# A change to a kernel

A Trainium2 kernel in Tile. Each change is traced through the code before it is run; then its result is given, and at the end why.

## The inputs

From the reference program:

~~~python
D_MODEL = 1024
BATCH = 1
SEQ = 1024
DEPTH = 1
N_MEM = 256
EPS = 1e-6
S5_WIDTH = D_MODEL // 2
S5_GROUP = 16
S5_GROUPS = S5_WIDTH // S5_GROUP
S5_STATE = 64
DT_MIN = 1e-3
DT_MAX = 1e-1
M_WIDTH = D_MODEL // 2
M_HEADS = 4
M_HEAD_DIM = M_WIDTH // M_HEADS
M_CONV = 4
M_CHUNK = 128
X_HEADS = 4
X_HEAD_DIM = D_MODEL // X_HEADS
D_FF = ((8 * D_MODEL // 3 + 255) // 256) * 256
FFN_CONV = 3
IN_WIDTHS = (S5_WIDTH, M_WIDTH, M_WIDTH, M_WIDTH, M_WIDTH, M_HEADS, M_HEADS, 2 * D_MODEL)
IN_WIDTH = sum(IN_WIDTHS)
kernel_name = "hybrid_s5_mlstm_gated_xattn_convffn"
~~~

The reference program's inputs, by name, type and shape:

~~~text
x: float32 [1, 1024, 1024]
mem: float32 [1, 256, 1024]
mix_norm_g: float32 [1, 1024]
w_in: float32 [1, 1024, 4616]
s5_lam_re: float32 [1, 32, 64]
s5_lam_im: float32 [1, 32, 64]
s5_b_re: float32 [1, 32, 64, 16]
s5_b_im: float32 [1, 32, 64, 16]
s5_c_re: float32 [1, 32, 16, 64]
s5_c_im: float32 [1, 32, 16, 64]
s5_d: float32 [1, 32, 16]
s5_log_dt: float32 [1, 32]
s5_w_glu: float32 [1, 512, 512]
s5_b_glu: float32 [1, 512]
m_conv_w: float32 [1, 4, 1024]
m_conv_b: float32 [1, 1024]
m_b_i: float32 [1, 4]
m_b_f: float32 [1, 4]
m_norm_g: float32 [1, 512]
w_br_s5: float32 [1, 512, 1024]
w_br_m: float32 [1, 512, 1024]
b_gate: float32 [1, 2048]
w_out: float32 [1, 1024, 1024]
x_norm_g: float32 [1, 1024]
mem_norm_g: float32 [1, 1024]
x_wq: float32 [1, 1024, 1024]
x_wkv: float32 [1, 1024, 2048]
x_wo: float32 [1, 1024, 1024]
f_norm_g: float32 [1, 1024]
f_w_up: float32 [1, 1024, 5632]
f_conv_w: float32 [1, 3, 5632]
f_conv_b: float32 [1, 5632]
f_w_down: float32 [1, 2816, 1024]
final_norm_g: float32 [1024]
~~~

## The kernel

This version passes the check below. Parts that the changes do not touch are left out, as marked.

~~~python
from contextlib import ExitStack
import math
import concourse.bass as bass
import concourse.tile as tile
from concourse import mybir
from concourse._compat import with_exitstack
from concourse.masks import make_identity
F32 = mybir.dt.float32
F32R = mybir.dt.float32r
I32 = mybir.dt.int32
AF = mybir.ActivationFunctionType
ALU = mybir.AluOpType
AX = mybir.AxisListType
PSUM = bass.MemoryType.PSUM
DRAM = bass.MemoryType.DRAM
P = 128
T = 1024
D = 1024
KD = D // P
NCH = T // P
EPS = 1e-6
MAGIC = 12582912.0
# ... lines 23 to 26 left out
DFF = 2816
NF = DFF // P
NH = 4
GROUPS = 32
CHG = 16
STATES = 64
BLK = 8
NBLK = T // BLK
PAIRS = GROUPS // 2
QP = 4
NS = 34
NX = 10
COLS = {}
# ... lines 40 to 47 left out
NCOLS = _at
def _f32r(v):
    import numpy as np
    b = np.float32(v).view(np.uint32).astype(np.int64)
    b = (b + 0x800) & ~0xFFF
    return float(np.uint32(b).view(np.float32))
# ... lines 54 to 57 left out
def hybrid_layer(ctx: ExitStack, tc: tile.TileContext, a, dbg=None):
    nc = tc.nc
    cp = ctx.enter_context(tc.tile_pool(name="cp", bufs=1))
    sp = ctx.enter_context(tc.tile_pool(name="sp", bufs=1))
    wp = ctx.enter_context(tc.tile_pool(name="wp", bufs=2))
    sm = ctx.enter_context(tc.tile_pool(name="sm", bufs=1))
    pm = ctx.enter_context(tc.tile_pool(name="pm", bufs=1, space=PSUM))
    dr = ctx.enter_context(tc.tile_pool(name="dr", bufs=1, space=DRAM))
    seq = [0]
    def nm(s):
        seq[0] += 1
        return f"{s}_{seq[0]}"
    def S(dt=F32, shape=(P, T)):
        return sp.tile(list(shape), dt, tag="S", bufs=NS, name=nm("S"))
    def X(dt=F32, shape=(P, T)):
        return sp.tile(list(shape), dt, tag="X", bufs=NX, name=nm("X"))
    def psM():
        return pm.tile([P, T], F32, tag="M", bufs=2, name=nm("M"))
    def psA():
        return pm.tile([P, 512], F32, tag="A", bufs=4, name=nm("A"))
    def small(shape, tag, bufs=1, dt=F32):
        return sm.tile(list(shape), dt, tag=tag, bufs=bufs, name=nm(tag))
    def dump(name, t, idx=None):
        if dbg is not None and name in dbg:
            d = dbg[name] if idx is None else dbg[name][idx]
            nc.sync.dma_start(out=d, in_=t)
    V, A, G, PE = nc.vector, nc.scalar, nc.gpsimd, nc.tensor
    cols = cp.tile([P, NCOLS], F32, name="cols")
    A.dma_start(out=cols, in_=a["cols"])
    def col(name, i=0, n=1):
        o, _ = COLS[name]
        return cols[:, o + i : o + i + n]
    ident = cp.tile([P, P], F32, name="ident")
    make_identity(nc, ident)
    ones = cp.tile([P, 1], F32, name="ones")
    G.memset(ones, 1.0)
    mask = cp.tile([P, P], F32, name="mask")
# ... lines 95 to 97 left out
    ctab = cp.tile([P, NBLK], F32, name="ctab")
    G.iota(ctab, pattern=[[1, NBLK]], base=0, channel_multiplier=0,
           allow_small_or_imprecise_dtypes=True)
    halfpi = cp.tile([P, 1], F32, name="halfpi")
    V.memset(halfpi, math.pi / 2)
    mhalf = cp.tile([P, 8], F32, name="mhalf")
    V.memset(mhalf, -0.5)
    def split(hi, lo, src, lo_eng=None):
        A.copy(out=hi, in_=src)
        (lo_eng or V).tensor_tensor(out=lo, in0=src, in1=hi.bitcast(F32), op=ALU.subtract)
    wcount = [0]
    def load_w(src, shape):
        fw = shape[0] * shape[1]
        raw = wp.tile([P, T], F32, tag="WR", name=nm("WR"))[:, :fw]
        nc.sync.dma_start(out=raw.rearrange("p (k n) -> p k n", k=shape[0]), in_=src)
        hi = wp.tile([P, T], F32R, tag="WH", name=nm("WH"))[:, :fw]
        lo = wp.tile([P, T], F32R, tag="WL", name=nm("WL"))[:, :fw]
        wcount[0] += 1
        split(hi, lo, raw, G if wcount[0] % 2 else V)
        return (hi.rearrange("p (k n) -> p k n", k=shape[0]),
                lo.rearrange("p (k n) -> p k n", k=shape[0]))
    def gemm_part(ps, wk, xh, xl, width, first, last):
        wh, wl = wk
        spans = [(s, min(s + 512, width)) for s in range(0, width, 512)]
        for lhsT, rhs, is_first, is_last in ((wh, xh, True, False), (wh, xl, False, False), (wl, xh, False, True)):
            for s, e in spans:
                PE.matmul(ps[:, s:e], lhsT, rhs[:, s:e], start=first and is_first, stop=last and is_last)
    def ntile(src, xs, nk=KD, width=T):
        wh, wl = load_w(src, (nk, P))
        ps = psM()
        for k in range(nk):
            gemm_part(ps, (wh[:, k, :], wl[:, k, :]), xs[k][0], xs[k][1], width, k == 0, k == nk - 1)
        return ps
    def rstd_col(sq, n, out):
        ps = psA()
        ntt = out.shape[1]
        for j in range(ntt):
            PE.matmul(ps[:, j : j + 1], sq[:, j * P : (j + 1) * P], ones[:, 0:1], start=True, stop=True)
        t = small([P, 8], "ms", 2)
        V.tensor_scalar(out=t[:, :ntt], in0=ps[:, :ntt], scalar1=1.0 / n, scalar2=EPS, op0=ALU.mult, op1=ALU.add)
        G.tensor_tensor(out=out, in0=t[:, :ntt], in1=mhalf[:, :ntt], op=ALU.pow)
    def bcast_col(cvec, halves):
        for i, ps in enumerate(halves):
            for j in range(4):
                PE.matmul(ps[:, j * P : (j + 1) * P], cvec[:, 4 * i + j : 4 * i + j + 1].broadcast_to([P, P]),
                          ident, start=True, stop=True)
    def rstd_bc(rcol, out):
        h = [psA(), psA()]
        bcast_col(rcol, h)
        for i in range(2):
            A.copy(out=out[:, 512 * i : 512 * i + 512], in_=h[i])
    def sq_acc(acc, x, first):
        if first:
            A.activation(out=acc, in_=x, func=AF.Square)
        else:
            t = X()
            A.activation(out=t, in_=x, func=AF.Square)
            V.tensor_tensor(out=acc, in0=acc, in1=t, op=ALU.add)
    def scaled_split(x, g, lo_eng=None):
        hi, lo = S(F32R), S(F32R)
        A.activation(out=hi, in_=x, func=AF.Copy, scale=g)
        V.scalar_tensor_tensor(out=lo, in0=x, scalar=g, in1=hi.bitcast(F32), op0=ALU.mult, op1=ALU.subtract)
        return hi, lo
    hx = []
    sqs = X()
    for k in range(KD):
        xr = X()
        nc.sync.dma_start(out=xr, in_=a["xT"][k])
        hx.append(scaled_split(xr, col("mix_g", k)))
        sq_acc(sqs, xr, k == 0)
    r1 = cp.tile([P, 8], F32, name="r1")
    rstd_col(sqs, D, r1)
    rb = S()
    rstd_bc(r1, rb)
    u_tiles = []
    Ud = dr.tile([512, BLK, NBLK], F32, name="Ud")
    Kd = dr.tile([GROUPS, CHG, 7 * CHG + P], F32, name="Kd")
    for j in range(4):
        ps = ntile(a["w_in"][j], hx)
        u = S()
        V.tensor_tensor(out=u.rearrange("p (s c) -> p c s", s=BLK), in0=ps.rearrange("p (c s) -> p c s", s=BLK),
                        in1=rb.rearrange("p (c s) -> p c s", s=BLK), op=ALU.mult)
        nc.sync.dma_start(out=Ud[j * P : (j + 1) * P].rearrange("p s c -> p (s c)"), in_=u)
        u_tiles.append(u)
        dump("u", u, j)
    n16 = 2 * PAIRS
    def sv(i, tile_, w=PAIRS):
        return tile_[:, i * PAIRS : i * PAIRS + w]
    def acc_exp(dst, x, w, tmp):
        n, r, p_, s_, ib = tmp
        V.tensor_scalar(out=x, in0=x, scalar1=-104.0, scalar2=89.0, op0=ALU.max, op1=ALU.min)
        V.tensor_scalar(out=n, in0=x, scalar1=LOG2E, scalar2=MAGIC, op0=ALU.mult, op1=ALU.add)
        V.tensor_scalar_add(n, n, -MAGIC)
        V.scalar_tensor_tensor(out=r, in0=n, scalar=-LN2_HI, in1=x, op0=ALU.mult, op1=ALU.add)
        V.scalar_tensor_tensor(out=r, in0=n, scalar=-LN2_LO, in1=r, op0=ALU.mult, op1=ALU.add)
        V.tensor_scalar_mul(p_, r, 1.0 / 5040)
        for c in (1.0 / 720, 1.0 / 120, 1.0 / 24, 1.0 / 6, 0.5, 1.0):
            V.scalar_tensor_tensor(out=p_, in0=p_, scalar=c, in1=r, op0=ALU.add, op1=ALU.mult)
        V.tensor_scalar_add(p_, p_, 1.0)
        V.tensor_scalar(out=s_, in0=n, scalar1=0.5, scalar2=MAGIC, op0=ALU.mult, op1=ALU.add)
        V.tensor_scalar_add(s_, s_, -MAGIC)
        V.tensor_tensor(out=n, in0=n, in1=s_, op=ALU.subtract)
        V.tensor_scalar(out=ib, in0=n, scalar1=127.0, scalar2=8388608.0, op0=ALU.add, op1=ALU.mult)
        V.tensor_tensor(out=p_, in0=p_, in1=ib.bitcast(F32), op=ALU.mult)
        V.tensor_scalar(out=ib, in0=s_, scalar1=127.0, scalar2=8388608.0, op0=ALU.add, op1=ALU.mult)
        V.tensor_tensor(out=dst, in0=p_, in1=ib.bitcast(F32), op=ALU.mult)
    def frac(dst, src, tmp):
        V.tensor_scalar(out=tmp, in0=src, scalar1=MAGIC, scalar2=-MAGIC, op0=ALU.add, op1=ALU.add)
        V.tensor_tensor(out=dst, in0=src, in1=tmp, op=ALU.subtract)
    def sincos(cos_out, sin_out, f, t1, t2, t3):
        A.activation(out=t1, in_=f, func=AF.Sin, scale=math.pi)
        A.activation(out=t2, in_=f, func=AF.Abs)
        A.activation(out=t2, in_=t2, func=AF.Sin, scale=-math.pi, bias=halfpi)
        V.scalar_tensor_tensor(out=sin_out, in0=t1, scalar=2.0, in1=t2, op0=ALU.mult, op1=ALU.mult)
        V.tensor_tensor(out=t3, in0=t1, in1=t1, op=ALU.mult)
        V.tensor_scalar(out=cos_out, in0=t3, scalar1=-2.0, scalar2=1.0, op0=ALU.mult, op1=ALU.add)
    BC = S()
    A.dma_start(out=BC, in_=a["s5_bc"])
    bcv = BC.rearrange("p (x q h) -> p x q h", x=4, q=PAIRS)
    tau_hi = small([P, PAIRS], "tau_hi")
    tau_lo = small([P, PAIRS], "tau_lo")
    rho = small([P, PAIRS], "rho")
    pw = S()[:, : 27 * PAIRS].rearrange("p (x j q) -> p x j q", x=3, j=9)
    tm = X()
    tmi = small([P, 2 * PAIRS], "tmi", 1, I32)
    lr, li = col("lam_re", 0, PAIRS), col("lam_im", 0, PAIRS)
    def tv(i, w=PAIRS):
        return tm[:, i * 2 * PAIRS : i * 2 * PAIRS + w]
    dt = tv(0)
    V.tensor_copy(out=tv(1), in_=col("log_dt", 0, PAIRS))
    acc_exp(dt, tv(1), PAIRS, (tv(2), tv(3), tv(4), tv(5), tmi[:, :PAIRS]))
    ex = tv(1, 2 * PAIRS)
    th = tv(6)
    V.tensor_tensor(out=ex[:, :PAIRS], in0=lr, in1=dt, op=ALU.mult)
    V.tensor_scalar_mul(ex[:, PAIRS:], ex[:, :PAIRS], float(BLK))
    V.tensor_tensor(out=th, in0=li, in1=dt, op=ALU.mult)
    mg = tv(7, 2 * PAIRS)
    acc_exp(mg, ex, 2 * PAIRS, (tv(2, 32), tv(3, 32), tv(4, 32), tv(5, 32), tmi))
    V.tensor_copy(out=rho, in_=mg[:, PAIRS:])
    thh = small([P, PAIRS], "thh", 1, F32R)
    V.tensor_copy(out=thh, in_=th)
    thf = thh.bitcast(F32)
    thl = tv(8)
    V.tensor_tensor(out=thl, in0=th, in1=thf, op=ALU.subtract)
# ... lines 242 to 250 left out
        V.tensor_tensor(out=fb, in0=fb, in1=fc, op=ALU.add)
        V.scalar_tensor_tensor(out=fb, in0=thf, scalar=TC3 * m, in1=fb, op0=ALU.mult, op1=ALU.add)
        V.scalar_tensor_tensor(out=fb, in0=thl, scalar=TC2 * m, in1=fb, op0=ALU.mult, op1=ALU.add)
# ... lines 254 to 266 left out
    V.tensor_tensor(out=pw[:, 0, 1, :], in0=mg[:, :PAIRS], in1=cs, op=ALU.mult)
    V.tensor_tensor(out=pw[:, 1, 1, :], in0=mg[:, :PAIRS], in1=sn, op=ALU.mult)
    def cmul(dr_, di_, ar, ai, br, bi, t1, t2, t3, t4, eng=None):
        e = eng or V
        e.tensor_tensor(out=t1, in0=ar, in1=br, op=ALU.mult)
        e.tensor_tensor(out=t2, in0=ai, in1=bi, op=ALU.mult)
        e.tensor_tensor(out=t3, in0=ar, in1=bi, op=ALU.mult)
        e.tensor_tensor(out=t4, in0=ai, in1=br, op=ALU.mult)
        e.tensor_tensor(out=dr_, in0=t1, in1=t2, op=ALU.subtract)
        e.tensor_tensor(out=di_, in0=t3, in1=t4, op=ALU.add)
# ... lines 277 to 288 left out
    V.tensor_tensor(out=c1, in0=lr, in1=lr, op=ALU.mult)
    V.tensor_tensor(out=c2, in0=li, in1=li, op=ALU.mult)
    V.tensor_tensor(out=c1, in0=c1, in1=c2, op=ALU.add)
    V.reciprocal(out=c1, in_=c1)
    V.tensor_tensor(out=c2, in0=am, in1=lr, op=ALU.mult)
    V.tensor_tensor(out=c3, in0=ai, in1=li, op=ALU.mult)
    V.tensor_tensor(out=c2, in0=c2, in1=c3, op=ALU.add)
    V.tensor_tensor(out=c2, in0=c2, in1=c1, op=ALU.mult)
    V.tensor_tensor(out=c3, in0=ai, in1=lr, op=ALU.mult)
    V.tensor_tensor(out=c4, in0=am, in1=li, op=ALU.mult)
    V.tensor_tensor(out=c3, in0=c3, in1=c4, op=ALU.subtract)
    V.tensor_tensor(out=c3, in0=c3, in1=c1, op=ALU.mult)
# ... lines 301 to 308 left out
    y_tiles = []
    def s5_quarter(qi):
# ... lines 311 to 314 left out
        tt = [t_[i // 2][:, (i % 2) * 512 : (i % 2) * 512 + 512] for i in range(4)]
        t4 = [t.rearrange("p (q j h) -> p q j h", q=QP, j=BLK) for t in tt]
        def bco(x, nj):
            return bcv[:, x, q0 : q0 + QP, :].unsqueeze(2).broadcast_to([P, QP, nj, CHG])
        def pwo(x, j0, nj):
            return pw[:, x, j0 : j0 + nj, q0 : q0 + QP].rearrange("p j q -> p q j").unsqueeze(3).broadcast_to([P, QP, nj, CHG])
# ... lines 321 to 346 left out
        A.copy(out=kk, in_=pk[0:32, :])
# ... lines 348 to 360 left out
        for j in range(BLK):
            nc.sync.dma_start(out=xgv[j * CHG : (j + 1) * CHG],
                              in_=Ud[qi * P : (qi + 1) * P, BLK - 1 - j, :].rearrange("(g h) c -> h g c", h=CHG))
            A.dma_start(out=dtv[j * CHG : (j + 1) * CHG],
                        in_=Kd[qi * 8 : qi * 8 + 8, :, j * CHG : j * CHG + P].rearrange("g h k -> h g k"))
        tb_ = X()
        Tr = tb_[:, :512].rearrange("p (q c) -> p q c", q=QP)
        Ti = tb_[:, 512:].rearrange("p (q c) -> p q c", q=QP)
        ta = [X(), X()]
        aa = [ta[i // 2][:, (i % 2) * 512 : (i % 2) * 512 + 512].rearrange("p (q c) -> p q c", q=QP) for i in range(4)]
        cb = ctab.unsqueeze(1).broadcast_to([P, QP, NBLK])
        V.tensor_tensor(out=aa[0], in0=cb, in1=tau_hi[:, q0 : q0 + QP].unsqueeze(2).broadcast_to([P, QP, NBLK]), op=ALU.mult)
        frac(aa[0], aa[0], aa[1])
        V.tensor_tensor(out=aa[1], in0=cb, in1=tau_lo[:, q0 : q0 + QP].unsqueeze(2).broadcast_to([P, QP, NBLK]), op=ALU.mult)
        V.tensor_tensor(out=aa[0], in0=aa[0], in1=aa[1], op=ALU.add)
        sincos(Tr, Ti, aa[0], aa[1], aa[2], aa[3])
        pf = [psA(), psA()]
        for q in range(QP):
            for x in range(2):
                for g in range(2):
                    PE.matmul(pf[x][64 * g : 64 * g + 64, q * P : (q + 1) * P], abtv[:, x, q, 64 * g : 64 * g + 64],
                              xgv[:, 2 * q + g, :], start=True, stop=True)
        pfv = [p.rearrange("p (q c) -> p q c", q=QP) for p in pf]
        gz = X()
# ... lines 385 to 388 left out
        V.tensor_tensor(out=cc[0], in0=Tr, in1=pfv[0], op=ALU.mult)
        V.tensor_tensor(out=cc[1], in0=Ti, in1=pfv[1], op=ALU.mult)
        V.tensor_tensor(out=cc[2], in0=Tr, in1=pfv[1], op=ALU.mult)
        V.tensor_tensor(out=cc[3], in0=Ti, in1=pfv[0], op=ALU.mult)
# ... lines 393 to 402 left out
        L = NBLK - 1
        V.tensor_tensor(out=cc[0], in0=Tr, in1=Gr, op=ALU.mult)
        G.tensor_tensor(out=cc[1], in0=Ti, in1=Gi, op=ALU.mult)
        V.tensor_tensor(out=cc[2], in0=Tr, in1=Gi, op=ALU.mult)
        G.tensor_tensor(out=cc[3], in0=Ti, in1=Gr, op=ALU.mult)
        V.tensor_tensor(out=Sr[:, :, 1:], in0=cc[0][:, :, :L], in1=cc[1][:, :, :L], op=ALU.subtract)
        V.tensor_tensor(out=Si[:, :, 1:], in0=cc[2][:, :, :L], in1=cc[3][:, :, :L], op=ALU.add)
        py = [psA(), psA()]
        for g in range(2):
            rows = slice(64 * g, 64 * g + 64)
            for q in range(QP):
                o = py[g][:, q * P : (q + 1) * P]
                PE.matmul(o, xgv[:, 2 * q + g, :], dtv[:, 2 * q + g, :], start=True, stop=False)
                PE.matmul(o, Sr[rows, q, :], carv[rows, q, 1:9, :].rearrange("p j h -> p (j h)"), start=False, stop=False)
                PE.matmul(o, Si[rows, q, :], caiv[rows, q, 1:9, :].rearrange("p j h -> p (j h)"), start=False, stop=True)
        yt = X()
        ytv = yt.rearrange("p (s q g h) -> p s q g h", s=BLK, q=QP, g=2)
        for g in range(2):
            A.copy(out=ytv[:, :, :, g, :].rearrange("p s q h -> p q s h"),
                   in_=py[g].rearrange("p (q s h) -> p q s h", q=QP, s=BLK))
        u = u_tiles[qi]
        for i in range(2):
            pt = psA()
            for s in range(4):
                PE.transpose(pt[:, s * P : (s + 1) * P], ytv[:, 4 * i + s].rearrange("p q g h -> p (q g h)"), ident)
            uh = u[:, 512 * i : 512 * i + 512]
            V.scalar_tensor_tensor(out=uh, in0=uh, scalar=col("s5_d", qi), in1=pt, op0=ALU.mult, op1=ALU.add)
        y = S()
        A.activation(out=y.rearrange("p (c s) -> p s c", s=BLK), in_=u.rearrange("p (s c) -> p s c", s=BLK),
                     func=AF.Gelu_apprx_tanh)
        y_tiles.append(y)
        dump("y0", y, qi)
    for qi in range(4):
        s5_quarter(qi)
    v_tiles = [S() for _ in range(4)]
    def vview(tt):
        return v_tiles[tt // 2][:, (tt % 2) * 512 : (tt % 2) * 512 + 512]
    wif = small([P, KD, 8], "wif")
    A.dma_start(out=wif, in_=a["w_if"])
    wifh = small([P, KD, 8], "wifh", 1, F32R)
    wifl = small([P, KD, 8], "wifl", 1, F32R)
    split(wifh, wifl, wif)
    gate_if = small([P, 2, NH, NCH], "gate_if")
    for half in range(2):
        wv = []
        for kk_ in range(2):
            raw = wp.tile([P, T], F32, tag="WR", name=nm("WR"))
            nc.sync.dma_start(out=raw.rearrange("p (k n) -> p k n", k=4), in_=a["w_v"][half, kk_])
            hi, lo = S(F32R), S(F32R)
            split(hi, lo, raw)
            wv.append((hi.rearrange("p (k n) -> p k n", k=4), lo.rearrange("p (k n) -> p k n", k=4)))
        for tt in range(NCH):
            ps = psM()
            tok = slice(tt * P, tt * P + P)
            for k in range(KD):
                wh, wl = wv[k // 4][0][:, k % 4, :], wv[k // 4][1][:, k % 4, :]
                xh, xl = hx[k][0][:, tok], hx[k][1][:, tok]
                f, l = k == 0, k == KD - 1
                PE.matmul(ps[:, :256], xh, wh, start=f, stop=False)
                PE.matmul(ps[:, :256], xh, wl, start=False, stop=False)
                PE.matmul(ps[:, :256], xl, wh, start=False, stop=l)
                if half == 0:
                    PE.matmul(ps[:, 512:520], xh, wifh[:, k, :], start=f, stop=False)
                    PE.matmul(ps[:, 512:520], xh, wifl[:, k, :], start=False, stop=False)
                    PE.matmul(ps[:, 512:520], xl, wifh[:, k, :], start=False, stop=l)
            A.activation(out=vview(tt)[:, half * 256 : half * 256 + 256], in_=ps[:, :256], func=AF.Copy, scale=r1[:, tt : tt + 1])
            if half == 0:
                V.tensor_scalar(out=gate_if[:, :, :, tt], in0=ps[:, 512:520].rearrange("p (x h) -> p x h", x=2),
                                scalar1=r1[:, tt : tt + 1], scalar2=None, op0=ALU.mult)
    for tt in range(NCH):
        dump("v", vview(tt), tt)
    gr = S()
    def row(i):
        return gr[0:32, i * P : (i + 1) * P]
    pg = psA()
    for x in range(2):
        PE.transpose(pg[0:32, x * P : (x + 1) * P], gate_if[:, x].rearrange("p h c -> p (h c)"), ident)
    ig, xf, ls, bcum, aa_, cmax, Mx, tmpr = [row(i) for i in range(8)]
    bi, bf = col("b_i")[0:32], col("b_f")[0:32]
    V.tensor_scalar(out=ig, in0=pg[0:32, 0:P], scalar1=bi, scalar2=None, op0=ALU.add)
    V.tensor_scalar(out=xf, in0=pg[0:32, P : 2 * P], scalar1=bf, scalar2=None, op0=ALU.add)
    A.activation(out=ls, in_=xf, func=AF.Abs)
    A.activation(out=ls, in_=ls, func=AF.Sigmoid)
    A.activation(out=ls, in_=ls, func=AF.Ln)
    V.scalar_tensor_tensor(out=ls, in0=xf, scalar=0.0, in1=ls, op0=ALU.min, op1=ALU.add)
    one_r = ones[0:32, 0:1].broadcast_to([32, P])
    V.tensor_tensor_scan(out=bcum, data0=one_r, data1=ls, initial=0.0, op0=ALU.mult, op1=ALU.add)
    V.tensor_tensor(out=aa_, in0=ig, in1=bcum, op=ALU.subtract)
    V.tensor_tensor_scan(out=cmax, data0=one_r, data1=aa_, initial=-3e38, op0=ALU.mult, op1=ALU.max)
    gm = small([P, 8], "gm")
    V.tensor_copy(out=gm[0:32, 0:1], in_=bcum[:, P - 1 : P])
    V.tensor_tensor(out=gm[0:32, 1:2], in0=bcum[:, P - 1 : P], in1=cmax[:, P - 1 : P], op=ALU.add)
    pg2 = psA()
    for i in range(2):
        PE.matmul(pg2[0:1, 32 * i : 32 * i + 32], gm[0:32, i : i + 1], ident[0:32, 0:32], start=True, stop=True)
    mr = S()[:, : 192].rearrange("p (x c) -> p x c", x=6)
    V.tensor_copy(out=mr[0:1, 0:2, :].rearrange("p x c -> p (x c)"), in_=pg2[0:1, 0:64])
    for h in range(NH):
        hs = slice(8 * h, 8 * h + 8)
        V.tensor_tensor_scan(out=mr[0:1, 2, hs], data0=mr[0:1, 0, hs], data1=mr[0:1, 1, hs], initial=0.0,
                             op0=ALU.add, op1=ALU.max)
# ... lines 504 to 506 left out
    V.tensor_copy(out=mpv[:, :, 1:], in_=mnv[:, :, : NCH - 1])
    V.tensor_tensor(out=mr[0:1, 4, :], in0=mr[0:1, 0, :], in1=mr[0:1, 3, :], op=ALU.add)
    V.tensor_tensor(out=mr[0:1, 4, :], in0=mr[0:1, 4, :], in1=mr[0:1, 2, :], op=ALU.subtract)
    A.activation(out=mr[0:1, 4, :], in_=mr[0:1, 4, :], func=AF.Exp)
    pg3 = psA()
    PE.matmul(pg3[:, 0:32], ones[0:1, 0:1].broadcast_to([1, P]), mr[0:1, 4, :], start=True, stop=True)
    PE.matmul(pg3[0:32, 32:33], mr[0:1, 2, :], ones[0:1, 0:1], start=True, stop=True)
    PE.matmul(pg3[0:32, 33:34], mr[0:1, 3, :], ones[0:1, 0:1], start=True, stop=True)
    decay = small([P, 32], "decay")
    V.tensor_copy(out=decay, in_=pg3[:, 0:32])
    V.tensor_copy(out=gm[0:32, 2:4], in_=pg3[0:32, 32:34])
    mn_c, mp_c = gm[0:32, 2:3], gm[0:32, 3:4]
    V.tensor_scalar(out=Mx, in0=cmax, scalar1=mp_c, scalar2=None, op0=ALU.max)
    V.tensor_tensor(out=gm[0:32, 4:5], in0=gm[0:32, 0:1], in1=mn_c, op=ALU.subtract)
    V.tensor_tensor(out=ls, in0=bcum, in1=Mx, op=ALU.add)
    A.activation(out=ls, in_=ls, func=AF.Exp, scale=-1.0)
    A.activation(out=xf, in_=Mx, func=AF.Exp, scale=-1.0, bias=mp_c)
    A.activation(out=ig, in_=aa_, func=AF.Exp, bias=gm[0:32, 4:5])
    V.tensor_scalar_mul(cmax, Mx, -1.0)
    Rd = dr.tile([2, 32, P], F32, name="Rd")
    nc.sync.dma_start(out=Rd[0], in_=cmax)
    nc.sync.dma_start(out=Rd[1], in_=xf)
    pg4 = psA()
    for i, r_ in enumerate((aa_, ls, ig)):
        PE.transpose(pg4[:, 32 * i : 32 * i + 32], r_, ident[0:32, 0:32])
    gcol = small([P, 3, 32], "gcol")
    V.tensor_copy(out=gcol[:, 0:2].rearrange("p x c -> p (x c)"), in_=pg4[:, 0:64])
    DSC = P ** -0.5
    V.tensor_scalar_mul(gcol[:, 2], pg4[:, 64:96], DSC)
    dump("gcol", gcol.rearrange("p x c -> p (x c)"))
    def proj_head(h):
        qk = []
        for i in range(2):
            ps = ntile(a["w_in"][4 + 4 * i + h], hx)
            raw, acc = X(), S()
            V.tensor_tensor(out=raw, in0=ps, in1=rb, op=ALU.mult)
            ct = 4 * i + h
            A.activation(out=acc, in_=raw, func=AF.Identity, scale=col("mcw", 4 * ct + 3), bias=col("mcb", ct))
            for d_ in range(1, 4):
                V.scalar_tensor_tensor(out=acc[:, d_:], in0=raw[:, : T - d_], scalar=col("mcw", 4 * ct + 3 - d_),
                                       in1=acc[:, d_:], op0=ALU.mult, op1=ALU.add)
            A.activation(out=acc, in_=acc, func=AF.Silu)
            qk.append(acc)
        ps = ntile(a["w_in"][12 + h], hx)
        so = S()
        V.tensor_tensor(out=so, in0=ps, in1=rb, op=ALU.mult)
        A.activation(out=so, in_=so, func=AF.Sigmoid)
        dump("q", qk[0], h)
        dump("k", qk[1], h)
        return qk[0], qk[1], so
    def mlstm_head(h, qt, kt, so):
        c8 = slice(8 * h, 8 * h + 8)
        dm, qw = X(), X()
        for i, t_ in ((0, dm), (1, qw)):
            nc.sync.dma_start(out=t_, in_=Rd[i, c8].rearrange("c t -> (c t)").partition_broadcast(P))
        G.tensor_tensor(out=dm.rearrange("p (c t) -> p c t", c=NCH), in0=dm.rearrange("p (c t) -> p c t", c=NCH),
                        in1=mask.unsqueeze(1).broadcast_to([P, NCH, P]), op=ALU.add)
        for c in range(NCH):
            A.activation(out=dm[:, c * P : (c + 1) * P], in_=dm[:, c * P : (c + 1) * P], func=AF.Exp,
                         bias=gcol[:, 0, 8 * h + c : 8 * h + c + 1])
        G.tensor_tensor(out=qw, in0=qt, in1=qw, op=ALU.mult)
        kw, Cs = X(), X()
        ncol = small([P, NCH], "ncol", 2)
        for i in range(2):
            pt = psA()
            for c in range(4):
                PE.transpose(pt[:, c * P : (c + 1) * P], kt[:, (4 * i + c) * P : (4 * i + c + 1) * P], ident)
            V.tensor_tensor(out=kw[:, 512 * i : 512 * i + 512].rearrange("p (c d) -> p c d", c=4),
                            in0=pt.rearrange("p (c d) -> p c d", c=4),
                            in1=gcol[:, 2, 8 * h + 4 * i : 8 * h + 4 * i + 4].unsqueeze(2).broadcast_to([P, 4, P]), op=ALU.mult)
        pn = psA()
        for c in range(NCH - 1):
            PE.matmul(pn[:, c : c + 1], kw[:, c * P : (c + 1) * P], ones[:, 0:1], start=True, stop=True)
        V.tensor_copy(out=ncol[:, 1:2], in_=pn[:, 0:1])
        for c in range(1, NCH - 1):
            V.scalar_tensor_tensor(out=ncol[:, c + 1 : c + 2], in0=ncol[:, c : c + 1], scalar=decay[:, 8 * h + c : 8 * h + c + 1],
                                   in1=pn[:, c : c + 1], op0=ALU.mult, op1=ALU.add)
        for i in range(2):
            pc = psA()
            for c in range(4 * i, min(4 * i + 4, NCH - 1)):
                cs_ = slice((c % 4) * P, (c % 4) * P + P)
                PE.matmul(pc[:, cs_], kw[:, c * P : (c + 1) * P], vview(c)[:, h * P : (h + 1) * P], start=True, stop=True)
            for c in range(4 * i, min(4 * i + 4, NCH - 1)):
                cs_ = slice((c % 4) * P, (c % 4) * P + P)
                o = Cs[:, (c + 1) * P : (c + 2) * P]
                if c == 0:
# ... lines 593 to 596 left out
        for i in range(2):
            pq = psA()
            for c in range(4 * i, 4 * i + 4):
                cs_ = slice(c * P, c * P + P)
                PE.matmul(pq[:, (c % 4) * P : (c % 4) * P + P], kt[:, cs_], qt[:, cs_], start=True, stop=True)
            dh = dm[:, 512 * i : 512 * i + 512]
            V.scalar_tensor_tensor(out=dh, in0=pq, scalar=DSC, in1=dh, op0=ALU.mult, op1=ALU.mult)
        pd = psA()
        for c in range(NCH):
            cs_ = slice(c * P, c * P + P)
            PE.matmul(pd[:, c : c + 1], dm[:, cs_], ones[:, 0:1], start=True, stop=c == 0)
            if c:
                PE.matmul(pd[:, c : c + 1], qw[:, cs_], ncol[:, c : c + 1], start=False, stop=True)
        dc = small([P, 4, NCH], "dc", 2)
        V.tensor_copy(out=dc[:, 0], in_=pd[:, :NCH])
        V.scalar_tensor_tensor(out=dc[:, 1], in0=dc[:, 0], scalar=-1.0, in1=dc[:, 0], op0=ALU.mult, op1=ALU.max)
        V.tensor_tensor(out=dc[:, 1], in0=dc[:, 1], in1=gcol[:, 1, c8], op=ALU.max)
        V.reciprocal(out=dc[:, 0], in_=dc[:, 1])
        for i in range(2):
            pq = psA()
            for c in range(4 * i, 4 * i + 4):
                cs_ = slice(c * P, c * P + P)
                o = pq[:, (c % 4) * P : (c % 4) * P + P]
                PE.matmul(o, vview(c)[:, h * P : (h + 1) * P], dm[:, cs_], start=True, stop=c == 0)
                if c:
                    PE.matmul(o, Cs[:, cs_], qw[:, cs_], start=False, stop=True)
            sh = so[:, 512 * i : 512 * i + 512]
            V.tensor_tensor(out=sh, in0=sh, in1=pq, op=ALU.mult)
        sq = X()
        A.activation(out=sq, in_=so, func=AF.Square)
        ps_ = psA()
        for c in range(NCH):
            PE.matmul(ps_[:, c : c + 1], sq[:, c * P : (c + 1) * P], ones[:, 0:1], start=True, stop=True)
        rec = dc[:, 0]
        V.tensor_tensor(out=dc[:, 1], in0=rec, in1=rec, op=ALU.mult)
        V.tensor_tensor(out=dc[:, 1], in0=dc[:, 1], in1=ps_[:, :NCH], op=ALU.mult)
        V.tensor_scalar(out=dc[:, 1], in0=dc[:, 1], scalar1=1.0 / P, scalar2=EPS, op0=ALU.mult, op1=ALU.add)
        G.tensor_tensor(out=dc[:, 2], in0=dc[:, 1], in1=mhalf, op=ALU.pow)
        V.tensor_tensor(out=dc[:, 3], in0=dc[:, 2], in1=rec, op=ALU.mult)
        hb = [psA(), psA()]
        bcast_col(dc[:, 3], hb)
        for i in range(2):
            sh = so[:, 512 * i : 512 * i + 512]
            V.scalar_tensor_tensor(out=sh, in0=sh, scalar=col("m_g", h), in1=hb[i], op0=ALU.mult, op1=ALU.mult)
        dump("ym", so, h)
        return so
    hp = [proj_head(0), proj_head(1)]
    ysp = []
    for j in range(4):
        hi, lo = X(F32R), X(F32R)
        split(hi, lo, y_tiles[j])
        ysp.append((hi, lo))
    for j in range(4):
        ps = ntile(a["w_glu"][j], ysp, nk=4)
        sg = X()
        A.activation(out=sg, in_=ps, func=AF.Sigmoid, bias=col("b_glu", j))
        G.tensor_tensor(out=y_tiles[j], in0=y_tiles[j], in1=sg, op=ALU.mult)
        dump("y2", y_tiles[j], j)
    ym = []
    for h in range(NH):
        ym.append(mlstm_head(h, *hp[h]))
        if h + 2 < NH:
            hp.append(proj_head(h + 2))
    def split_new(src, lo_eng=None):
        hi, lo = S(F32R), S(F32R)
        split(hi, lo, src, lo_eng)
        return hi, lo
    y5s = [split_new(y_tiles[j]) for j in range(4)]
    yms = [split_new(ym[j]) for j in range(4)]
    merged = []
    for n in range(KD):
        mt = X()
        for i, ys in ((0, y5s), (1, yms)):
            ps = ntile(a["w_in"][16 + 8 * i + n], hx)
            gt = X()
            V.tensor_tensor(out=gt, in0=ps, in1=rb, op=ALU.mult)
            A.activation(out=gt, in_=gt, func=AF.Sigmoid, bias=col("b_gate", 8 * i + n))
            pb = ntile(a["w_br"][i, n], ys, nk=4)
            if i == 0:
                V.tensor_tensor(out=mt, in0=gt, in1=pb, op=ALU.mult)
            else:
                V.tensor_tensor(out=gt, in0=gt, in1=pb, op=ALU.mult)
                G.tensor_tensor(out=mt, in0=mt, in1=gt, op=ALU.add)
        dump("merged", mt, n)
        merged.append(mt)
    mgs = [split_new(m) for m in merged]
    def resid(ws, xs, x_of, g_name):
        xo, xg_ = [], []
        sq = X()
        for n in range(KD):
            ps = ntile(ws[n], xs)
            xt = x_of(n)
            V.tensor_tensor(out=xt, in0=xt, in1=ps, op=ALU.add)
            xg_.append(scaled_split(xt, col(g_name, n)))
            sq_acc(sq, xt, n == 0)
            xo.append(xt)
        return xo, xg_, sq
    def x_load(n):
        t = X()
        nc.sync.dma_start(out=t, in_=a["xT"][n])
        return t
    x1, x1g, sq1 = resid(a["w_out"], mgs, x_load, "x_g")
    for n in range(KD):
        dump("x1", x1[n], n)
    r2 = cp.tile([P, 8], F32, name="r2")
    rstd_col(sq1, D, r2)
    r2s = cp.tile([P, 8], F32, name="r2s")
    V.tensor_scalar_mul(r2s, r2, 256.0 ** -0.5)
    r2n = cp.tile([P, 8], F32, name="r2n")
    V.tensor_scalar_mul(r2n, r2, -(256.0 ** -0.5))
    NM = 256
    mraw = [S(), S()]
    mv = [mraw[k // 4][:, (k % 4) * NM : (k % 4) * NM + NM] for k in range(KD)]
    msq = X()
    for i in range(2):
        nc.sync.dma_start(out=mraw[i].rearrange("p (k m) -> p k m", k=4), in_=a["memT"][i])
    mh = [(S(F32R), S(F32R)) for _ in range(2)]
    mhv = []
    for k in range(KD):
        w = slice((k % 4) * NM, (k % 4) * NM + NM)
        hi, lo = mh[k // 4][0][:, w], mh[k // 4][1][:, w]
        A.activation(out=hi, in_=mv[k], func=AF.Copy, scale=col("mem_g", k))
        V.scalar_tensor_tensor(out=lo, in0=mv[k], scalar=col("mem_g", k), in1=hi.bitcast(F32), op0=ALU.mult, op1=ALU.subtract)
        mhv.append((hi, lo))
        if k == 0:
            A.activation(out=msq[:, :NM], in_=mv[k], func=AF.Square)
        else:
            A.activation(out=msq[:, NM : 2 * NM], in_=mv[k], func=AF.Square)
            V.tensor_tensor(out=msq[:, :NM], in0=msq[:, :NM], in1=msq[:, NM : 2 * NM], op=ALU.add)
    rm = cp.tile([P, 2], F32, name="rm")
    rstd_col(msq, D, rm)
    rmb = S()[:, :NM]
    pmb = psA()
    for j in range(2):
        PE.matmul(pmb[:, j * P : (j + 1) * P], rm[:, j : j + 1].broadcast_to([P, P]), ident, start=True, stop=True)
    A.copy(out=rmb, in_=pmb[:, :NM])
# ... lines 733 to 735 left out
        ps = ntile(a["w_k"][n], mhv, width=NM)
        V.tensor_tensor(out=kv_k[n], in0=ps[:, :NM], in1=rmb, op=ALU.mult)
# ... lines 738 to 740 left out
        wh, wl = load_w(a["w_vv"][k].unsqueeze(1), (1, T))
# ... lines 742 to 750 left out
        A.activation(out=Vt[m], in_=pvs[m], func=AF.Copy, scale=rm[:, m : m + 1])
# ... lines 752 to 754 left out
        ps = ntile(a["w_q"][n], x1g)
        q_ = S()
        A.copy(out=q_, in_=ps)
        qx.append(q_)
    oT = [(S(F32R), S(F32R)) for _ in range(KD)]
    for half in range(2):
# ... lines 761 to 801 left out
    r3 = cp.tile([P, 8], F32, name="r3")
# ... lines 803 to 805 left out
    def up_conv(ct):
        ps = ntile(a["w_up"][ct], x2g)
        raw, acc = S(), S()
        V.tensor_tensor(out=raw, in0=ps, in1=rb3, op=ALU.mult)
        A.activation(out=acc, in_=raw, func=AF.Identity, scale=col("fcw", 3 * ct + 2), bias=col("fcb", ct))
        for d_ in range(1, 3):
            V.scalar_tensor_tensor(out=acc[:, d_:], in0=raw[:, : T - d_], scalar=col("fcw", 3 * ct + 2 - d_),
                                   in1=acc[:, d_:], op0=ALU.mult, op1=ALU.add)
        return acc
    FCH = 2
    def ups(fs):
        gs = []
        for f in fs:
            ga = up_conv(f)
            A.activation(out=ga, in_=ga, func=AF.Gelu_apprx_tanh)
            gb = up_conv(NF + f)
            G.tensor_tensor(out=gb, in0=ga, in1=gb, op=ALU.mult)
            gs.append(split_new(gb))
        return gs
    def downs(fs, gs):
        ws = [load_w(a["w_down"][f].unsqueeze(1), (1, T)) for f in fs]
        for n in range(KD):
            ps = psM()
            for i in range(len(fs)):
                cs_ = slice(n * P, (n + 1) * P)
                gemm_part(ps, (ws[i][0][:, 0, cs_], ws[i][1][:, 0, cs_]), gs[i][0], gs[i][1], T, i == 0, i == len(fs) - 1)
            V.tensor_tensor(out=x2[n], in0=x2[n], in1=ps, op=ALU.add)
# ... lines 833 to 840 left out
    sq3 = S()
    for n in range(KD):
        sq_acc(sq3, x2[n], n == 0)
    r4 = cp.tile([P, 8], F32, name="r4")
    rstd_col(sq3, D, r4)
    rb4 = S()
    rstd_bc(r4, rb4)
    for n in range(KD):
        V.scalar_tensor_tensor(out=x2[n], in0=x2[n], scalar=col("fin_g", n), in1=rb4, op0=ALU.mult, op1=ALU.mult)
        (nc.sync if n % 2 else A).dma_start(out=a["out"][n], in_=x2[n])
def _layout(inp):
    import numpy as np
    def c(v):
        return np.ascontiguousarray(v)
    def chan(v):
        return np.asarray(v).reshape(-1, P).T
    w_in = np.asarray(inp["w_in"])[0]
    def ntiles(w):
        k, n = w.shape
        return c(w.reshape(k // P, P, n // P, P).transpose(2, 1, 0, 3))
    o = {}
    o["xT"] = c(np.asarray(inp["x"])[0].T.reshape(KD, P, T))
    o["memT"] = c(np.asarray(inp["mem"])[0].T.reshape(2, 4, P, 256).transpose(0, 2, 1, 3))
    sel = np.concatenate([w_in[:, 0:1536], w_in[:, 2048:2560], w_in[:, 2568:4616]], axis=1)
    o["w_in"] = ntiles(sel)
    o["w_v"] = c(w_in[:, 1536:2048].reshape(2, 4, P, 2, 256).transpose(3, 0, 2, 1, 4))
    o["w_if"] = c(w_in[:, 2560:2568].reshape(KD, P, 8).transpose(1, 0, 2))
    o["w_glu"] = ntiles(np.asarray(inp["s5_w_glu"])[0])
    o["w_br"] = c(np.stack([ntiles(np.asarray(inp["w_br_s5"])[0]), ntiles(np.asarray(inp["w_br_m"])[0])]))
    o["w_out"] = ntiles(np.asarray(inp["w_out"])[0])
    o["w_q"] = ntiles(np.asarray(inp["x_wq"])[0])
    wkv = np.asarray(inp["x_wkv"])[0]
    o["w_k"] = ntiles(wkv[:, :D])
    o["w_vv"] = c(wkv[:, D:].reshape(KD, P, D))
    o["w_o"] = ntiles(np.asarray(inp["x_wo"])[0])
    o["w_up"] = ntiles(np.asarray(inp["f_w_up"])[0])
    o["w_down"] = c(np.asarray(inp["f_w_down"])[0].reshape(NF, P, D))
    def pairs(v):
        v = np.asarray(v)[0]
        return v.reshape(PAIRS, 2, STATES, *v.shape[2:]).transpose(1, 2, 0, *range(3, v.ndim + 1)).reshape(P, -1)
    o["s5_bc"] = c(np.concatenate([
        pairs(inp["s5_b_re"]), pairs(inp["s5_b_im"]),
        pairs(np.asarray(inp["s5_c_re"]).transpose(0, 1, 3, 2)), pairs(np.asarray(inp["s5_c_im"]).transpose(0, 1, 3, 2))], axis=1))
    parts = {
        "mix_g": chan(inp["mix_norm_g"]), "x_g": chan(inp["x_norm_g"]), "f_g": chan(inp["f_norm_g"]),
        "fin_g": chan(inp["final_norm_g"]), "mem_g": chan(inp["mem_norm_g"]), "b_gate": chan(inp["b_gate"]),
        "s5_d": chan(inp["s5_d"]), "b_glu": chan(inp["s5_b_glu"]), "m_g": chan(inp["m_norm_g"]),
        "mcw": np.asarray(inp["m_conv_w"])[0].reshape(4, 8, P).transpose(2, 1, 0).reshape(P, 32),
        "mcb": chan(inp["m_conv_b"]),
        "fcw": np.asarray(inp["f_conv_w"])[0].reshape(3, 44, P).transpose(2, 1, 0).reshape(P, 132),
        "fcb": chan(inp["f_conv_b"]),
        "lam_re": pairs(inp["s5_lam_re"]), "lam_im": pairs(inp["s5_lam_im"]),
        "log_dt": np.repeat(np.asarray(inp["s5_log_dt"])[0].reshape(PAIRS, 2).T, STATES, axis=0),
    }
    for n in ("b_i", "b_f"):
        parts[n] = np.zeros((P, 1), np.float32)
        parts[n][:32, 0] = np.repeat(np.asarray(inp["m_" + n])[0], 8)
    o["cols"] = c(np.concatenate([parts[n] for n in COLS], axis=1))
    return o
def build(shapes, debug=None):
    import concourse.bacc as bacc
    nc = bacc.Bacc("TRN2", target_bir_lowering=False, num_devices=1)
    a = {}
    for n, s in shapes.items():
        a[n] = nc.dram_tensor(f"in_{n}_dram", s, F32, kind="ExternalInput").ap()
    a["out"] = nc.dram_tensor("out_0_dram", (KD, P, T), F32, kind="ExternalOutput").ap()
    dbg = None
    if debug:
        dbg = {n: nc.dram_tensor(f"dbg_{n}", s, F32, kind="ExternalOutput").ap() for n, s in debug.items()}
    with tile.TileContext(nc) as tc:
        hybrid_layer(tc, a, dbg)
    return nc
def kernel(**inputs):
    import numpy as np
    from concourse.bass_utils import run_bass_kernel_spmd
    o = _layout(inputs)
    nc = build({n: v.shape for n, v in o.items()})
    r = run_bass_kernel_spmd(nc, [{f"in_{n}_dram": v for n, v in o.items()}], core_ids=[0])
    out = r.results[0]["out_0_dram"]
    return np.ascontiguousarray(out.reshape(D, T).T).reshape(1, T, D)
~~~

## The check

Each version is built for the chip and then run in the instruction-level simulator with its race detector on. The run must end, and the outputs must be finite and agree with the reference within bounds. A version can fail by a data race, a semaphore race, a deadlock, NaN or inf, wrong values, a read of memory that it has not written, or a refusal by the build. The simulator fills memory that was never written with NaN and refuses most reads of bytes that still belong to an earlier tile. Tile gives a tile its slot at its first write; tiles of one tag take their slots in the order in which the code first writes them, while other ready work may be reordered; a deadlock over slots is found when the kernel is built.

## Change 1, to the kernel above

~~~diff
--- before.py
+++ after.py
@@ -160,11 +160,21 @@
         return hi, lo
     hx = []
     sqs = X()
+    pu = [psM(), psM()]
+    pus = [[p[:, :512], p[:, 512:]] for p in pu] + [[psA(), psA()]]
     for k in range(KD):
         xr = X()
         nc.sync.dma_start(out=xr, in_=a["xT"][k])
+        wh, wl = load_w(a["w_u"][k].unsqueeze(1), (1, 384))
         hx.append(scaled_split(xr, col("mix_g", k)))
         sq_acc(sqs, xr, k == 0)
+        xh, xl = hx[k]
+        for j in range(3):
+            cj = slice(j * P, (j + 1) * P)
+            for w_, x_, f, l in ((wh, xh, True, False), (wh, xl, False, False), (wl, xh, False, True)):
+                for i in range(2):
+                    PE.matmul(pus[j][i], w_[:, 0, cj], x_[:, 512 * i : 512 * i + 512],
+                              start=k == 0 and f, stop=k == KD - 1 and l)
     r1 = cp.tile([P, 8], F32, name="r1")
     rstd_col(sqs, D, r1)
     rb = S()
@@ -173,10 +183,14 @@
     Ud = dr.tile([512, BLK, NBLK], F32, name="Ud")
     Kd = dr.tile([GROUPS, CHG, 7 * CHG + P], F32, name="Kd")
     for j in range(4):
-        ps = ntile(a["w_in"][j], hx)
         u = S()
-        V.tensor_tensor(out=u.rearrange("p (s c) -> p c s", s=BLK), in0=ps.rearrange("p (c s) -> p c s", s=BLK),
-                        in1=rb.rearrange("p (c s) -> p c s", s=BLK), op=ALU.mult)
+        if j == 3:
+            p3 = ntile(a["w_in"][0], hx)
+            pus.append([p3[:, :512], p3[:, 512:]])
+        for i in range(2):
+            V.tensor_tensor(out=u.rearrange("p (s c) -> p c s", s=BLK)[:, 64 * i : 64 * i + 64],
+                            in0=pus[j][i].rearrange("p (c s) -> p c s", s=BLK),
+                            in1=rb[:, 512 * i : 512 * i + 512].rearrange("p (c s) -> p c s", s=BLK), op=ALU.mult)
         nc.sync.dma_start(out=Ud[j * P : (j + 1) * P].rearrange("p s c -> p (s c)"), in_=u)
         u_tiles.append(u)
         dump("u", u, j)
@@ -421,53 +435,47 @@
             A.copy(out=ytv[:, :, :, g, :].rearrange("p s q h -> p q s h"),
                    in_=py[g].rearrange("p (q s h) -> p q s h", q=QP, s=BLK))
         u = u_tiles[qi]
+        yu = X()
         for i in range(2):
             pt = psA()
             for s in range(4):
                 PE.transpose(pt[:, s * P : (s + 1) * P], ytv[:, 4 * i + s].rearrange("p q g h -> p (q g h)"), ident)
-            uh = u[:, 512 * i : 512 * i + 512]
-            V.scalar_tensor_tensor(out=uh, in0=uh, scalar=col("s5_d", qi), in1=pt, op0=ALU.mult, op1=ALU.add)
-        y = S()
-        A.activation(out=y.rearrange("p (c s) -> p s c", s=BLK), in_=u.rearrange("p (s c) -> p s c", s=BLK),
+            V.scalar_tensor_tensor(out=yu[:, 512 * i : 512 * i + 512], in0=u[:, 512 * i : 512 * i + 512],
+                                   scalar=col("s5_d", qi), in1=pt, op0=ALU.mult, op1=ALU.add)
+        A.activation(out=u.rearrange("p (c s) -> p s c", s=BLK), in_=yu.rearrange("p (s c) -> p s c", s=BLK),
                      func=AF.Gelu_apprx_tanh)
-        y_tiles.append(y)
-        dump("y0", y, qi)
+        y_tiles.append(u)
+        dump("y0", u, qi)
     for qi in range(4):
         s5_quarter(qi)
     v_tiles = [S() for _ in range(4)]
     def vview(tt):
         return v_tiles[tt // 2][:, (tt % 2) * 512 : (tt % 2) * 512 + 512]
-    wif = small([P, KD, 8], "wif")
-    A.dma_start(out=wif, in_=a["w_if"])
-    wifh = small([P, KD, 8], "wifh", 1, F32R)
-    wifl = small([P, KD, 8], "wifl", 1, F32R)
-    split(wifh, wifl, wif)
     gate_if = small([P, 2, NH, NCH], "gate_if")
+    KG = ((0, 3), (3, 6), (6, 8))
     for half in range(2):
         wv = []
-        for kk_ in range(2):
-            raw = wp.tile([P, T], F32, tag="WR", name=nm("WR"))
-            nc.sync.dma_start(out=raw.rearrange("p (k n) -> p k n", k=4), in_=a["w_v"][half, kk_])
-            hi, lo = S(F32R), S(F32R)
+        for k0, k1 in KG:
+            n_ = (k1 - k0) * 260
+            raw = wp.tile([P, T], F32, tag="WR", name=nm("WR"))[:, :n_]
+            nc.sync.dma_start(out=raw.rearrange("p (k n) -> p k n", n=260), in_=a["w_v"][half, k0:k1].rearrange("k p n -> p k n"))
+            hi, lo = S(F32R)[:, :n_], S(F32R)[:, :n_]
             split(hi, lo, raw)
-            wv.append((hi.rearrange("p (k n) -> p k n", k=4), lo.rearrange("p (k n) -> p k n", k=4)))
+            for k in range(k0, k1):
+                wv.append((hi[:, (k - k0) * 260 : (k - k0 + 1) * 260], lo[:, (k - k0) * 260 : (k - k0 + 1) * 260]))
         for tt in range(NCH):
-            ps = psM()
+            ps = psM()[:, :260]
             tok = slice(tt * P, tt * P + P)
             for k in range(KD):
-                wh, wl = wv[k // 4][0][:, k % 4, :], wv[k // 4][1][:, k % 4, :]
+                wh, wl = wv[k]
                 xh, xl = hx[k][0][:, tok], hx[k][1][:, tok]
-                f, l = k == 0, k == KD - 1
-                PE.matmul(ps[:, :256], xh, wh, start=f, stop=False)
-                PE.matmul(ps[:, :256], xh, wl, start=False, stop=False)
-                PE.matmul(ps[:, :256], xl, wh, start=False, stop=l)
-                if half == 0:
-                    PE.matmul(ps[:, 512:520], xh, wifh[:, k, :], start=f, stop=False)
-                    PE.matmul(ps[:, 512:520], xh, wifl[:, k, :], start=False, stop=False)
-                    PE.matmul(ps[:, 512:520], xl, wifh[:, k, :], start=False, stop=l)
-            A.activation(out=vview(tt)[:, half * 256 : half * 256 + 256], in_=ps[:, :256], func=AF.Copy, scale=r1[:, tt : tt + 1])
-            if half == 0:
-                V.tensor_scalar(out=gate_if[:, :, :, tt], in0=ps[:, 512:520].rearrange("p (x h) -> p x h", x=2),
+                PE.matmul(ps, xh, wh, start=k == 0, stop=False)
+                PE.matmul(ps, xh, wl, start=False, stop=False)
+                PE.matmul(ps, xl, wh, start=False, stop=k == KD - 1)
+            nv = 260 - 8 * half
+            A.activation(out=vview(tt)[:, half * 260 : half * 260 + nv], in_=ps[:, :nv], func=AF.Copy, scale=r1[:, tt : tt + 1])
+            if half == 1:
+                V.tensor_scalar(out=gate_if[:, :, :, tt], in0=ps[:, 252:260].rearrange("p (x h) -> p x h", x=2),
                                 scalar1=r1[:, tt : tt + 1], scalar2=None, op0=ALU.mult)
     for tt in range(NCH):
         dump("v", vview(tt), tt)
@@ -537,7 +545,7 @@
     def proj_head(h):
         qk = []
         for i in range(2):
-            ps = ntile(a["w_in"][4 + 4 * i + h], hx)
+            ps = ntile(a["w_in"][1 + 4 * i + h], hx)
             raw, acc = X(), S()
             V.tensor_tensor(out=raw, in0=ps, in1=rb, op=ALU.mult)
             ct = 4 * i + h
@@ -547,7 +555,7 @@
                                        in1=acc[:, d_:], op0=ALU.mult, op1=ALU.add)
             A.activation(out=acc, in_=acc, func=AF.Silu)
             qk.append(acc)
-        ps = ntile(a["w_in"][12 + h], hx)
+        ps = ntile(a["w_in"][9 + h], hx)
         so = S()
         V.tensor_tensor(out=so, in0=ps, in1=rb, op=ALU.mult)
         A.activation(out=so, in_=so, func=AF.Sigmoid)
@@ -667,7 +675,7 @@
     for n in range(KD):
         mt = X()
         for i, ys in ((0, y5s), (1, yms)):
-            ps = ntile(a["w_in"][16 + 8 * i + n], hx)
+            ps = ntile(a["w_in"][13 + 8 * i + n], hx)
             gt = X()
             V.tensor_tensor(out=gt, in0=ps, in1=rb, op=ALU.mult)
             A.activation(out=gt, in_=gt, func=AF.Sigmoid, bias=col("b_gate", 8 * i + n))
@@ -861,10 +869,11 @@
     o = {}
     o["xT"] = c(np.asarray(inp["x"])[0].T.reshape(KD, P, T))
     o["memT"] = c(np.asarray(inp["mem"])[0].T.reshape(2, 4, P, 256).transpose(0, 2, 1, 3))
-    sel = np.concatenate([w_in[:, 0:1536], w_in[:, 2048:2560], w_in[:, 2568:4616]], axis=1)
+    sel = np.concatenate([w_in[:, 384:1536], w_in[:, 2048:2560], w_in[:, 2568:4616]], axis=1)
     o["w_in"] = ntiles(sel)
-    o["w_v"] = c(w_in[:, 1536:2048].reshape(2, 4, P, 2, 256).transpose(3, 0, 2, 1, 4))
-    o["w_if"] = c(w_in[:, 2560:2568].reshape(KD, P, 8).transpose(1, 0, 2))
+    o["w_u"] = c(w_in[:, :384].reshape(KD, P, 384))
+    vif = np.concatenate([w_in[:, 1536:2048], w_in[:, 2560:2568]], axis=1)
+    o["w_v"] = c(vif.reshape(KD, P, 2, 260).transpose(2, 0, 1, 3))
     o["w_glu"] = ntiles(np.asarray(inp["s5_w_glu"])[0])
     o["w_br"] = c(np.stack([ntiles(np.asarray(inp["w_br_s5"])[0]), ntiles(np.asarray(inp["w_br_m"])[0])]))
     o["w_out"] = ntiles(np.asarray(inp["w_out"])[0])
~~~

### Trace

**Step 1. The diff, hunk by hunk.**
- Input loop: two `psM()` tiles and two `psA()` tiles held open, a `load_w` of `w_u` per k, and 18 matmuls per k. Touches tags M, A, WR, WH, WL.
- u loop: three u tiles come from `pus`, the fourth from `ntile(a["w_in"][0], hx)`; the multiply is split in halves.
- `s5_quarter` tail: new `yu = X()`; the Gelu output goes back into `u`; the S tile `y` is gone.
- v and gate block: `wif`, `wifh`, `wifl` go; weights are 260 wide in three groups, so six S tiles per half; PSUM output is `[:, :260]`; gates come from half 1.
- `proj_head` and merge: `w_in` indices drop by 3.
- `_layout`: `w_in` starts at column 384; `w_u` is new; `w_v` is reshaped; `w_if` goes.

**Step 2. Are the six open groups in separate banks?** An M tile is 1024 fp32, 4 KiB, two banks; `p[:, :512]` and `p[:, 512:]` are one bank each. Each A tile is one bank. Thus `pus[0]`, `pus[1]`, `pus[2]` give six distinct banks, and each matmul writes 512 fp32, exactly one bank. The Trainium skill says in its PSUM page that a first-flag matmul clears the bits of the whole bank on the quadrants it writes, so two open groups in one bank and quadrant that both use the first flag would break each other; no two of these share a bank.
At k=0, `start=k == 0 and f` is true only for `(wh, xh)`, once per (j, i), and that is the first write of that bank. At k=4 no start is set. At k=7 the stop falls on `(wl, xh)`, the last in the tuple. Each bank gets 24 matmuls in one group. The accumulation holds.

**Step 3. Do the held PSUM slots starve anything?** M has 2 slots and both are held to the u loop. Nothing else in the input loop or the norm takes M. A has 4: two held, then `rstd_col` takes a third, and `rstd_bc` takes `h[0]`, `h[1]`. The `rstd_col` tile is finished with at its `V.tensor_scalar` read, and `bcast_col(rcol, h)` needs the result of that read. So the order is: two held, third for `ps`, fourth for `h[0]`, and `h[1]` takes the slot that `ps` has left. Would `h[1]` instead wait for `pus[2][0]`, whose reader needs `rb`? Only with strict rotation; slots are taken from a free pool, and `ps` frees without needing `rb`. No cycle on that footing.
At j=3 `ntile` needs one M slot. Its matmuls follow the j=0 and j=1 multiplies, which free both. Closed.

**Step 4. Is `w_u` laid out as the matmul reads it?** `w_in[:, :384].reshape(KD, P, 384)` gives row k·128+p. `a["w_u"][k].unsqueeze(1)` is [128, 1, 384], matching `raw` viewed with k=1 and 384 columns. `w_[:, 0, cj]` is [128, 128] for j=0 (0..127), 1 (128..255), 2 (256..383). The moving operand is 512 tokens, so the output is channels by tokens. `hx[k]` is appended before `xh, xl = hx[k]`. WR, WH and WL have two slots; a WH or WL tile for k=2 waits for the matmuls of k=0, and a WR tile for the `split` of k=0, all of which depend only on k=0 data. Closed.

**Step 5. Do the u halves tile the buffer?** Token t = 8c+s. For i=0 the PSUM half is tokens 0..511, c 0..63; the output is `[:, 0:64]` of the [128, 128, 8] view. For i=1, c is 64..127 and `rb[:, 512:1024]` is the matching half. All shapes are [128, 64, 8]. Only `in0` is in PSUM, so the VectorE limit of one PSUM input holds. `pus` has three entries when j=3 appends the fourth, so `pus[3]` exists. The DMA to `Ud` follows both writes.

**Step 6. Column indices.** The new selection has 1152 columns in its first piece, 9 tiles: index 0 is u columns 384..511, 1..4 q, 5..8 k. Then o is 9..12 and gates are 13..28. `1 + 4 * i + h` gives 1..8, `9 + h` gives 9..12, `13 + 8 * i + n` gives 13..28. The total is 29 tiles, 3712 columns: 1152+512+2048 = 3712. Agrees.

**Step 7. Reusing `u` in the S5 tail.** `yu` is written whole: i=0 columns 0..511, i=1 columns 512..1023, each reading `u` and `pt`. The activation then reads `yu` and overwrites `u`. Hazards on `u`: the earlier DMA into `Ud` and the two reads here; both are accesses of the same tile, which Tile tracks. The permutation now goes between different tiles, so no in-place scramble. Does a later reader want the old `u`? The printed lines read `u_tiles[qi]` only here; part of `s5_quarter` is left out.
The X tag has 10 slots. At the first write of `yu`, `yt` is live and still to be used; tiles such as `tb_`, `ta` and `gz` have only earlier readers in the printed lines, none depending on `yu`. They can drain, so no cycle appears.

**Step 8. S slots around the v block.** Live: `hx` 16, `rb` 1, the four u/y tiles, `v_tiles` 4, so 25; six for half 0 give 31 of 34. Half 1 first takes three slots, then waits for half 0's matmuls, which need nothing from half 1. First-write order is half 0 weights, then `v_tiles` in tt order, then half 1 weights. `BC` and `pw` have only earlier readers in the printed code. Afterwards two heads need 25+6 = 31, with `gr` and `mr` passing through, as their readers finish at `pg4` and `pg3`. The removed `y` only lowers the earlier demand. Closed.

**Step 9. The 260-wide groups.** `vif` is 520 columns; `w_v` is [2, 8, 128, 260]. Group (0,3) is 780 columns, (3,6) 780, (6,8) 520, all inside 1024. `wv` receives eight pairs, k in order: k=0 at 0..259, k=4 at 260..519 of group 1, k=7 at 260..519 of group 2. The PSUM output of 1040 bytes stays in the first bank of its M tile; one group per tile, start on the first, stop on `xl, wh` at k=7. Half 0 writes v 0..259; half 1 has `nv` 252 and writes 260..511. Gate columns are 512..519 of `vif`, hence 252..259 in half 1. The view x=2, h=4 puts the input gates first, as the widths order them. `gate_if` is filled for tt 0..7 before the `pg` transposes. `dump` and the heads read `v_tiles` only after both halves.

**Step 10. Removed names and engines.** `wifh` and `wifl` have no remaining printed reader. The weight count before later loads changes from 4 to 9, so the lo subtraction alternates the other way between GpSimd and VectorE; both work on SBUF only. The bitcast of a sliced `hi` also happens in `load_w`. No GpSimd operand moves to PSUM.

**Step 11. Weighing.** No fault stands. The riskiest access is the `h[1]` allocation in `rstd_bc` with two A slots held; it closes on the `V.tensor_scalar` read that frees the `rstd_col` tile before `bcast_col` can start. The forecast is a run that ends with values agreeing; residual doubt lies in left-out S5 lines.

Verdict before the run: it passes the check (chance of passing: 88 in 100).

### Result

The version passed the check.

## Why change 1 passed

A near version deadlocked:

~~~text
DeadlockException: Deadlock detected!
Tile WR_210_1278 (needed by I-1279, InstDMACopy from kernel.py::459) is waiting for a slot of tag 'WR' of pool 'wp' (bufs=2); all of that tag's slots are held by WR_204_1266, WR_207_1272.
Tile A_63_410 (needed by I-411, InstMatmult from kernel.py::135) is waiting for a slot of tag 'A' of pool 'pm' (bufs=4); all of that tag's slots are held by A_4_95, A_5_96, A_6_97, A_7_98.
If the tiles on a line above must be live at the same time, raise bufs= for their tag or give some of them another tag.
  line 924, in kernel: nc = build({n: v.shape for n, v in o.items()})
  line 917, in build: with tile.TileContext(nc) as tc:
~~~

From that version to this one (the hunks that bear on the fault; 4 others are left out):

~~~diff
--- before.py
+++ after.py
@@ -162,14 +162,13 @@
     sqs = X()
     pu = [psM(), psM()]
-    pu2 = [[psA(), psA()], [psA(), psA()]]
-    pus = [[p[:, :512], p[:, 512:]] for p in pu] + pu2
+    pus = [[p[:, :512], p[:, 512:]] for p in pu] + [[psA(), psA()]]
     for k in range(KD):
         xr = X()
         nc.sync.dma_start(out=xr, in_=a["xT"][k])
-        wh, wl = load_w(a["w_u"][k].unsqueeze(1), (1, 512))
+        wh, wl = load_w(a["w_u"][k].unsqueeze(1), (1, 384))
         hx.append(scaled_split(xr, col("mix_g", k)))
         sq_acc(sqs, xr, k == 0)
         xh, xl = hx[k]
-        for j in range(4):
+        for j in range(3):
             cj = slice(j * P, (j + 1) * P)
             for w_, x_, f, l in ((wh, xh, True, False), (wh, xl, False, False), (wl, xh, False, True)):
@@ -186,4 +185,7 @@
     for j in range(4):
         u = S()
+        if j == 3:
+            p3 = ntile(a["w_in"][0], hx)
+            pus.append([p3[:, :512], p3[:, 512:]])
         for i in range(2):
             V.tensor_tensor(out=u.rearrange("p (s c) -> p c s", s=BLK)[:, 64 * i : 64 * i + 64],
~~~

The tightest place is tag A, with `bufs=4`, between the input loop and the u multiplies. The line `pus = [[p[:, :512], p[:, 512:]] for p in pu] + [[psA(), psA()]]` holds two A slots until the j=2 multiplies. Those multiplies read `rb`, and `rb` is made by `rstd_col` and `rstd_bc`, which take A tiles themselves: `ps = psA()`, then `h = [psA(), psA()]`. Two slots stay free. `ps` takes one and `h[0]` the other; `h[1]` gets the slot that `ps` leaves after its `V.tensor_scalar` read, which needs nothing from `rb`.

The near version held four A tiles through `pu2 = [[psA(), psA()], [psA(), psA()]]`. Its message says that A_63_410, needed by an InstMatmult, waits while A_4_95, A_5_96, A_6_97 and A_7_98 hold every slot: the first four A tiles, so `pu2`. The waiting tile is the `ps` of `rstd_col`, the next A tile written: the message's kernel.py::135 is the matmul line of `rstd_col`. The holders could be freed only by multiplies that need `rb`, which needs that tile. The WR line of the message is likely a consequence further down the code.

Here the fourth u tile goes through `ntile(a["w_in"][0], hx)` at j=3, after the j=0 and j=1 multiplies have released both M slots. The deciding rule, slots held against `bufs`, comes from the message and the code.

On a chip. No chip run of this version is shown, and a pass in the simulator leaves that open.

The trace in hindsight. Step 3 decided it: two A slots held, two left for the norm, and the M slots free before `ntile` at j=3. The counts hold: six banks, 24 matmuls per bank (8 × 3), 29 `w_in` tiles of 3712 columns, six S tiles per half. Step 3 rested on a free pool instead of strict rotation ("slots are taken from a free pool"); the pass settles that `h[1]` finds a slot. Steps 7 and 8 rested partly on left-out lines of `s5_quarter` for X and S and for old `u`; the pass settles them for the build and simulator. No second fault was named.

To carry over. When accumulators are held open across a loop, count the slots of their tag that remain for the work whose result the accumulators' own readers need; here the norm needed A slots before any u accumulator could be released.
